# A change to a kernel

A Trainium2 kernel in raw Bass. Each change is traced through the code before it is run; then its result is given, and at the end why.

## The inputs

From the reference program:

~~~python
D_MODEL = 1024
BATCH = 1
SEQ = 512
DEPTH = 2
HEAD_DIM = 64
ROPE_DIMS = HEAD_DIM // 4
ROPE_THETA = 500000.0
Q_BLOCK = 128
CONV_W = 3
CONV_WIDTH = 512
DIFF_HEADS = 4
DIFF_V_DIM = 2 * HEAD_DIM
NSA_HEADS = 8
NSA_GROUPS = 2
NSA_HPG = NSA_HEADS // NSA_GROUPS
CMP_BLOCK = 32
CMP_STRIDE = 16
SEL_BLOCK = 64
SEL_TOPK = 16
N_LOCAL_SEL = 2
WINDOW = 512
PHI_HIDDEN = 128
BRANCH_WIDTH = 512
N_BRANCHES = 3
D_FF = 2816
ALPHA = (2 * DEPTH) ** 0.25
BETA = (8 * DEPTH) ** -0.25
LN_EPS = 1e-5
NEG = -1e30
BIG = 1e30
COL_SIZES = (CONV_WIDTH, CONV_WIDTH, CONV_WIDTH,
             DIFF_HEADS * 2 * HEAD_DIM, DIFF_HEADS * 2 * HEAD_DIM, DIFF_HEADS * DIFF_V_DIM,
             NSA_HEADS * HEAD_DIM, 6 * NSA_GROUPS * HEAD_DIM, N_BRANCHES * NSA_HEADS,
             N_BRANCHES * D_MODEL)
D_IN = sum(COL_SIZES)
SPLIT_POINTS = tuple(int(c) for c in np.cumsum(COL_SIZES)[:-1])
N_MIXERS = 2
N_A_LAYERS = (DEPTH + 1) // 2
N_B_LAYERS = DEPTH // 2
RMS_EPS = 1e-6
def setup_inputs(seed=0):
    out = dict(first_inputs(seed))
    for name, value in second_inputs(seed + 1).items():
        if name != "x":
            out[name + "_2"] = value
    return out
def setup_inputs(seed=0):
    import zlib
    import numpy as np
    out = dict(_drawn_inputs(seed))
    spreads = {}
    factors = {'diff_lambda': 2.957,
     'diff_subln': 6.569,
     'ffn_conv_b': 3.234,
     'a_gate_b_2': 8.0,
     'b_w1_2': 8.0,
     'b_w2_2': 8.0,
     'b_a0_2': 3.055,
     'b_a1_2': 3.023,
     'b_a2_2': 3.154,
     'b_gn_b_2': 8.0,
     'nsa_cmp_pos': 4.416,
     'a_conv_b_2': 3.256,
     'a_b_out_2': 3.48}
    for name, (base, spread) in spreads.items():
        noise = np.random.default_rng([zlib.crc32(name.encode()), seed]).standard_normal(out[name].shape)
        drawn = base * np.exp(spread * noise) if base else spread * noise
        out[name] = __import__('jax').numpy.asarray(drawn.astype(out[name].dtype))
    for name, factor in factors.items():
        out[name] = (out[name] * factor).astype(out[name].dtype)
    return out
~~~

## The kernel

This version passes the check below. Parts that the changes do not touch are left out, as marked.

~~~python
import concourse.bass as bass
from concourse import mybir
from concourse.alu_op_type import AluOpType as ALU
from contextlib import ExitStack
import math
import numpy as np
F32 = mybir.dt.float32
F32R = mybir.dt.float32r
ACT = mybir.ActivationFunctionType
AXX = mybir.AxisListType.X
P = 128
S = 512
D = 1024
KT = D // P
ST = S // P
DEPTH = 2
HD = 64
DH = 4
NH = 8
NG = 2
HPG = NH // NG
CMP_BLOCK, CMP_STRIDE = 32, 16
NCMP = (S - CMP_BLOCK) // CMP_STRIDE + 1
DFF = 2816
FT = DFF // P
ALPHA = (2 * DEPTH) ** 0.25
LN_EPS = 1e-5
NEG = -1e30
SCALE = HD ** -0.5
RING = 4
CHUNK = 8 * P
C_Z, C_DV, C_VSG, C_PHI, C_MERGE, C_WO, C_UP, C_DOWN = 28, 4, 4, 4, 36, 8, 2 * FT, 24
B_Z = 0
B_VSG = B_Z + C_Z
B_PHI = B_VSG + C_VSG
B_DV = B_PHI + C_PHI
B_MERGE = B_DV + C_DV
B_WO = B_MERGE + C_MERGE
B_UP = B_WO + C_WO
# ... lines 40 to 45 stand in the diff
def rot_bank(r):
    return 4 + r % 4 if r < R_NQ else 6 + r % 2
VSG_N = 2 * P + 3 * NH
PCOL = {}
_at = 0
for _name, _n in (("conv_a", 12), ("subln", 1), ("ln1_g", 8), ("ln1_b", 8), ("ln2_g", 8), ("ln2_b", 8),
                  ("up_w", 2 * FT * 3), ("up_b", 2 * FT), ("pos", 2 * CMP_BLOCK), ("phi_w2k", P), ("phi_w2v", HD),
                  ("lam", 4 * HD), ("lam_init", 1), ("lam_keep", 1)):
    PCOL[_name] = (_at, _n)
    _at += _n
NPAR = _at
CCOL = {}
_at = 0
for _name, _n in (("ident", P), ("rot", P), ("maskneg", P), ("mean", P), ("cmask", ST * NCMP),
                  ("cvalid", ST * NCMP), ("cos", S), ("sin", S), ("eps", 1)):
    CCOL[_name] = (_at, _n)
    _at += _n
NCST = _at
S2 = 256
MH, MT = 4, 2
MEM_TURNED = (6, 4, 4, 4)
F2T = 4 * KT
RMS_EPS, GN_EPS = 1e-6, 64e-5
LRU_C = 8.0
K0 = math.exp(-0.5)
RC = S // P
QU = 4
RU = RC * KT * 2 // QU
SUB = 32
C_LRU_IN, C_LRU_GATE, C_LRU_OUT = 16, 4, 8
C_RKV, C_LORA, C_RWO = 24, 4, 8
C_MQ, C_MK, C_MV, C_MO = 8, 8, 8, 8
HALF = F2T // 2
C_HUP, C_HDN = HALF, 2 * KT
B_MFF = C_MQ + C_MK + C_MV + C_MO
C_TAIL = B_MFF + 2 * (C_HUP + C_HDN)
B_LRU = DEPTH * CPL
B_TAIL0 = B_LRU + C_LRU_IN + C_LRU_GATE + C_LRU_OUT
B_RWKV = B_TAIL0 + C_TAIL
B_LORA = B_RWKV + KT
B_V = B_LORA + C_LORA
B_R = B_V + KT
B_RWO = B_R + KT
B_TAIL1 = B_RWO + C_RWO
N_CHUNKS = B_TAIL1 + C_TAIL
SPLIT_RUNS = ((B_LRU, C_LRU_IN), (B_LRU + C_LRU_IN + C_LRU_GATE, C_LRU_OUT + C_TAIL),
              (B_TAIL1 - C_RWO, C_RWO + C_TAIL))
SPL = CPL - C_PHI
def n_split(c):
    if c < CPL:
        return c if c <= B_PHI else c - C_PHI
    return DEPTH * SPL + sum(min(max(c - b, 0), n) for b, n in SPLIT_RUNS)
HI0 = KT
SRC = {n: KT * i for i, n in enumerate(("lru_in", "lru_out", "q0", "o0", "up0", "rwo", "q1", "o1", "up1"))}
NHR = D // HD
P2COL = {}
_at = 0
for _name, _n in (("ln", 2 * 6 * KT), ("mem_norm", KT), ("conv_w", 4 * KT), ("conv_b", KT), ("b_in", 2 * KT),
                  ("gate_b", 2 * KT), ("lam", KT), ("b_out", KT), ("mu", 6 * KT), ("w0", KT), ("a0", KT), ("k_k", KT),
                  ("k_a", KT), ("r_k", KT), ("gn_g", KT), ("gn_b", KT), ("rms_eps", 1), ("gn_eps", 1)):
    P2COL[_name] = (_at, _n)
    _at += _n
NPAR2 = _at
C2COL = {}
# ... lines 110 to 114 left out
UNITS = [("diff", qi, hp) for qi in range(ST) for hp in range(DH // 2)] + \
        [(b, qi, w) for b in (0, 1) for qi in range(ST) for w in range(HPG // 2)]
# ... lines 117 to 126 left out
def build(nc, a, out, stop=None):
    ctx = ExitStack()
    with ctx:
# ... lines 130 to 133 left out
        ps = ctx.enter_context(nc.psum_tensor("ps", [P, 8, 512], F32))
# ... lines 135 to 158 left out
        NB = NG * NCMP
# ... lines 160 to 180 left out
        VSG = sb("VSG", [P, ST, VSG_N])
# ... lines 182 to 187 left out
        H = sb("PHI", [P, 2, NG, NCMP])
        KCC = sb("KCC", [P, 32])
        VCC = sb("VCC", [32, NG, HD])
        CS = sb("CS", [P, ST, NH, NCMP])
# ... lines 192 to 210 left out
        tokc = sem("tokc")
# ... lines 212 to 216 left out
        cs_step = sem("cs_step")
# ... lines 218 to 255 left out
        YC_ADD = LE[:].rearrange("p a b c t -> p (a b c t)")[:, 0:HPG * HD]
# ... lines 257 to 265 left out
        CSF = CS[:].rearrange("p t h n -> p (t h n)")
# ... lines 267 to 366 left out
        def _(pe):
# ... lines 368 to 416 left out
            def tokens(split, j, part, n):
                pe.wait_ge(w_lo, split + 1)
                for t in range(ST):
                    for e in range(2):
                        k, c = 2 * part + e, slice(t * P, t * P + P)
                        ins = three(ps[:, t, 0:n], XH[:, k, c], XL[:, k, c], RH[:, j, e * 512:e * 512 + n],
                                    RL[:, j, e * 512:e * 512 + n], k == 0, k == KT - 1)
                ins.then_inc(used, 1)
            def shift(l, i):
                pe.wait_ge(ln["dve"], (l * 2 + i) * 3 + LN_FIRST)
                mm(ps[:, 4, :], cst("mean"), X[:, 0, :], start=True, stop=True).then_inc(ln["sums"], 1)
            def sums(l, i):
                at = l * 2 + i
                pe.wait_ge(ln["dve"], at * LN_DVE + LN_SUM)
                mm(ps[:, 4, :], cst("mean"), RS[:], start=True, stop=False)
                pe.wait_ge(ln["qadd"], at * (KT - 3) + KT - 3)
                mm(ps[:, 5, :], cst("mean"), QSUM, start=True, stop=False)
            def sums_of(l, i, n):
                at, last = l * 2 + i, n == KT - 1
                pe.wait_ge(ln["xc"], at * KT + n + 1)
                ins = mm(ps[:, 4, :], cst("mean"), X[:, n, :], start=False, stop=last)
                if last:
                    ins.then_inc(ln["sums"], 1)
                pe.wait_ge(ln["act"], at * LN_ACT + n + 1)
                ins = mm(ps[:, 5, :], cst("mean"), SQ[n % 2], start=False, stop=last)
                if last:
                    ins.then_inc(ln["sums"], 1)
            def scores(l, u):
                kind, qi, which = UNITS[u]
                W = (qi + 1) * P
                if u > 0:
                    pe.wait_ge(at_exp, l * NU + u)
                for m in ((0, 1, 2, 3) if kind == "diff" else (0, 2, 1, 3)):
                    if kind == "diff":
                        h, o = 2 * which + m // 2, (m % 2) * HD
                        q, k = Z[o:o + HD, Z_DQ + h, qi * P:W], Z[o:o + HD, Z_DK + h, 0:W]
                    else:
                        o, r = (m // 2) * HD, 2 * which + m % 2
                        q, k = Z[o:o + HD, Z_NQ + r, qi * P:W], Z[o:o + HD, Z_KS + kind, 0:W]
                    mm(ps[:, m, 0:W], q, k, start=True, stop=False)
                for m in range(4):
                    ins = mm(ps[:, m, qi * P:W], CONST_R[:, 0:P], CONST_R[:, P:2 * P], start=False, stop=True)
                ins.then_inc(at_sc, 1)
            def turn(l, u, i):
                kind, qi, which = UNITS[u]
                t = HEADS_BEFORE[u] + i
                if i == 0:
                    if kind == "diff":
                        pe.wait_ge(at_comb, l * (NU // 3) + u + 1)
                    else:
                        pe.wait_ge(at_exp, l * NU + u + 1)
                if i >= 2:
                    pe.wait_ge(at_pta, l * 2 * NU + 2 * u + i - 1)
                elif U_CS <= u < U_SEL:
                    pe.wait_ge(cs_pt, l * ST + u - U_CS + 1)
                elif u > U_SEL:
                    pe.wait_ge(at_ptd, l * 2 * (NU - U_SEL) + 2 * (u - 1 - U_SEL) + i + 1)
                elif u > 0:
                    pe.wait_ge(at_pta, l * 2 * NU + 2 * (u - 1) + i + 1)
                m = 2 * i if kind == "diff" else i
                for kb in range(qi + 1):
                    ins = nc.tensor.transpose(ps[:, 4 + t % 2, kb * P:kb * P + P],
                                              PROB[:, (u % 2) * 4 + m, kb * P:kb * P + P], cst("ident"))
                ins.then_inc(at_tr, 1)
            def values(l, u, i):
                kind, qi, which = UNITS[u]
# ... lines 483 to 489 stand in the diff
                        pe.wait_ge(at_out, l * NU + u)
                if i < 2:
                    pe.wait_ge(at_pta, l * 2 * NU + 2 * u + i + 1)
                else:
                    pe.wait_ge(at_ptd, l * 2 * (NU - U_SEL) + 2 * (u - U_SEL) + i - 1)
                for kb in range(qi + 1):
                    if kind == "diff":
                        h = 2 * which + i
                        o, v = ps[:, 6, i * P:i * P + P], DV[:, kb, h * P:h * P + P]
                    else:
                        c = kind * P + (i // 2) * HD
                        o, v = ps[:, 6, i * HD:i * HD + HD], VSG[:, kb, c:c + HD]
                    ins = mm(o, PT[:, t % 4, kb * P:kb * P + P], v, start=(kb == 0), stop=(kb == qi))
                ins.then_inc(at_av, 1)
            for l in range(DEPTH):
                Q = l * (CPL // RING)
                W0 = l * SPL
                first_quad(W0, 0, XH, XL, x_ready, l * 16, 2, (zc, l * C_Z), 2 if l == 0 else RING - 1)
                with pe.Fori(1, Z_DQ // RING) as i:
                    for j in range(RING):
                        pe.wait_ge(zc, l * C_Z + i * RING + (j + 1))
                        product(W0 + i * RING + j, j, j, XH, XL)
                def rotate(r0, r1):
                    for r in range(r0, r1):
                        if r > R_NQ:
                            pe.wait_ge(rope, l * NR + r - 1)
                        elif r >= 4:
                            pe.wait_ge(rope, l * NR + r - 3)
                        mm(ps[:, rot_bank(r), :], cst("rot"), Z[:, ROPE_TILES[r], :], start=True, stop=True).then_inc(rot, 1)
                pe.wait_ge(cst_in, 16)
                pe.wait_ge(const_r, 1)
                for q in range(Z_DQ // RING, C_Z // RING):
                    for j in range(RING):
                        pe.wait_ge(zc, l * C_Z + q * RING + (j + 1))
                        product(W0 + q * RING + j, j, j, XH, XL)
                    if Z_DQ // RING < q < C_Z // RING - 1:
# ... lines 526 to 535 stand in the diff
                    kv, j = c // 2, (B_PHI + c) % RING
                    arrived(Q + (B_PHI + c) // RING, j)
                    for e in range(8):
                        ins = mm(ps[0:NB, 4 + kv, 0:P], BLK[:, kv, c % 2, e, :], w(j, e),
                                 start=(c % 2 == 0 and e == 0), stop=(c % 2 == 1 and e == 7))
                    ins.then_inc(used, 1)
                rotate(R_NQ + 2, NR)
                pe.wait_ge(tokc, l * 8 + 4)
                for j in range(2):
                    tokens(W0 + n_split(B_DV + j), j, j, DH * P)
                pe.wait_ge(rope, l * NR + NR)
                pe.wait_ge(cmp_step, l * 6 + 2)
                for kv in range(2):
                    ins = nc.tensor.transpose(ps[:, 6, kv * NB:kv * NB + NB], HB[:, kv, :], cst("ident")[0:NB, 0:NB])
                ins.then_inc(cmp_step, 1)
                tokens(W0 + n_split(B_DV + 2), 2, 2, DH * P)
                pe.wait_ge(cmp_step, l * 6 + 4)
                for g in range(NG):
                    mm(ps[:, 4, g * 32:g * 32 + NCMP], par("phi_w2k"), H[:, 0, g, :], start=True, stop=True)
                    ins = mm(ps[0:NCMP, 5, g * HD:g * HD + HD], H[:, 1, g, :], par("phi_w2v"), start=True, stop=True)
                ins.then_inc(cmp_step, 1)
                tokens(W0 + n_split(B_DV + 3), 3, 3, DH * P)
                pe.wait_ge(cmp_step, l * 6 + 6)
                for qi in range(ST):
                    for g in range(NG):
                        for r in range(HPG):
# ... lines 562 to 572 stand in the diff
                    ins.then_inc(cs_tr, 1)
                def values_cs(u, qi):
                    pe.wait_ge(cs_pt, l * ST + qi + 1)
                    pe.wait_ge(at_out, l * NU + u)
                    for h in range(NH):
                        e = SCR[0:NCMP, qi % 2 * 2 + h // 4, (h % 4) * P:(h % 4) * P + P]
                        ins = mm(ps[:, 6, h * HD:h * HD + HD], e, VCC[0:NCMP, h // HPG, :], start=True, stop=True)
                    ins.then_inc(cs_av, 1)
                for u in range(NU):
                    if u + 1 < NU:
                        scores(l, u + 1)
# ... lines 584 to 590 stand in the diff
                    if U_CS <= u < U_SEL:
                        values_cs(u, u - U_CS)
                    n = HEADS_OF[u]
                    turn(l, u, 0)
                    for i in range(n):
                        if i + 1 < n:
                            turn(l, u, i + 1)
                        values(l, u, i)
                pe.wait_ge(yb_step, l * 4 + 4)
                for c in range(4):
                    for t in range(ST):
                        ins = nc.tensor.transpose(ps[:, c, t * P:t * P + P], YB[:, t, c, :], cst("ident"))
                    ins.then_inc(ytr, 1)
                pe.wait_ge(at_out, l * NU + NU)
                pe.wait_ge(sg, l * NGATE + NGATE)
                for c in range(4):
                    for t in range(ST):
                        ins = nc.tensor.transpose(ps[:, 4 + c, t * P:t * P + P],
                                                  YC[:, t, 2 * c:2 * c + 2, :].rearrange("p h d -> p (h d)"), cst("ident"))
                    ins.then_inc(ytr, 1)
                def branch(b, p, c):
                    pe.wait_ge(w_lo, W0 + (n_split(B_BR) + c + 1))
                    for e in range(2):
                        n = 2 * p + e
                        pe.wait_ge(mg, l * 24 + b * 8 + n + 1)
                        for k in range(4):
                            ins = three(ps[:, n % 4, :], wh(c % RING, e * 4 + k), wl(c % RING, e * 4 + k),
                                        YH[b * 4 + k], YLs[b * 4 + k], k == 0, k == 3)
                    ins.then_inc(used, 1)
                pe.wait_ge(y_lo, l * Y_N + 8)
                for b in range(3):
                    if b == 2:
                        pe.wait_ge(y_lo, l * Y_N + 12)
                    for p in range(4):
                        branch(b, p, 4 * b + p)
                first_quad(W0 + n_split(B_WO), 0, MR, ML, y_lo, l * Y_N + 12, 1, (mg, l * 24 + 24), skewed=True)
                shift(l, 0)
                for j in range(RING):
                    pe.wait_ge(x1pre, l * RING + RING + (j + 1))
                    product(W0 + (n_split(B_WO) + RING + j), j, j, MR, ML)
                sums(l, 0)
                sums_of(l, 0, KT - 2)
                sums_of(l, 0, KT - 1)
                first_quad(W0 + n_split(B_UP), 0, XH, XL, x1, l * KT, 1, (up_c, l * C_UP))
                with pe.Fori(1, C_UP // RING) as i:
                    for j in range(RING):
                        pe.wait_ge(up_c, l * C_UP + i * RING + (j + 1))
                        product(W0 + i * RING + (n_split(B_UP) + j), j, j, XH, XL)
                for i in range(2):
                    if i == 1:
                        shift(l, 1)
                    for n in range(4):
                        pe.wait_ge(up_c, l * C_UP + C_UP + n + 1)
                        pe.wait_ge(x2pre, l * RING + (i * RING + n + 1))
                        last = i == 1 and n == RING - 1
                        if last:
                            sums(l, 1)
                        for c in range(3):
                            f = 3 * n + c
                            pe.wait_ge(up_h, l * FT + min(8 * c + 8, FT) + 2)
                            pe.wait_ge(w_lo, W0 + (i * 12 + n_split(B_DOWN) + f + 1))
                            for k in range(8 * c, min(8 * c + 8, FT)):
                                if last and k == FT - 2:
                                    sums_of(l, 1, KT - 2)
# ... lines 655 to 953 left out
            def right_side(u, rows, last):
                B, o, n0, t, c = unit(u)
                tokens = slice(t.start + rows.start, t.start + rows.stop)
                for n in range(2):
                    mm(ps[rows, o + n, 0:P], AR[:, 1, n0 + n, tokens], B["sh"][:, n].rearrange("p h i -> p (h i)"), start=True, stop=False)
# ... lines 959 to 1041 left out
        def _(act):
# ... lines 1043 to 1099 left out
            last_slot(0)
            act.wait_ge(cst_in, 16)
            for l in range(DEPTH):
                C, Q = l * CPL, l * (CPL // RING)
                act.wait_ge(x_ready, l * 16 + 16)
                act.dma_start(PAR[:], a["par"][l]).then_inc(par_in, 16)
                for j in range(RING):
                    act.wait_ge(used, C + j + 1)
                    if j:
                        ahead(Q, j)
                    av(Z[:, j, :], ps[:, j, :], ACT.Copy).then_inc(zc, 1)
                with act.Fori(1, Z_NQ // RING) as i:
                    for j in range(RING):
                        act.wait_ge(used, C + i * RING + (j + 1))
                        ahead(Q + i, j)
                        av(Z[:, bass.ds(i * RING + j, 1), :], ps[:, j:j + 1, :], ACT.Copy).then_inc(zc, 1)
                for q, first in ((Z_NQ // RING, Z_KC), (Z_NQ // RING + 1, Z_NQ)):
                    for j in range(RING):
                        act.wait_ge(used, C + q * RING + (j + 1))
                        ahead(Q + q, j)
                        av(Z[:, first + j, :], ps[:, j, :], ACT.Copy).then_inc(zc, 1)
                def passed(c):
                    act.wait_ge(used, C + c + 1)
                    if not B_PHI <= c + 3 < B_DV:
                        round_chunk(Q + (c + 3) // RING, (c + 3) % RING)
                act.wait_ge(rope, l * NR + R_KC + 1)
                for r in range(2):
                    act.dma_start(SWAP[(1 - r) * HD:(1 - r) * HD + HD, :, :], Z[r * HD:r * HD + HD, Z_KC:Z_VC + 1, :]).then_inc(kv_swap, 16)
                for c in range(B_VSG, B_PHI):
                    passed(c)
                for t in range(ST):
                    av(VSG[:, t, :], ps[:, t, 0:VSG_N], ACT.Copy).then_inc(tokc, 1)
                act.wait_ge(tokc, l * 8 + 4)
                av(GSIG[:].rearrange("p t b h -> p t (b h)"), VSG[:, :, 2 * P:VSG_N], ACT.Sigmoid).then_inc(gsig, 1)
                for c in range(B_PHI, B_DV):
                    passed(c)
                for kv in range(2):
                    av(HB[:, kv, :], ps[0:NB, 4 + kv, 0:P], ACT.Gelu).then_inc(cmp_step, 1)
                for c in range(B_DV, B_MERGE):
                    passed(c)
                for t in range(ST):
                    av(DV[:, t, :], ps[:, t, :], ACT.Copy).then_inc(tokc, 1)
                act.wait_ge(lam_step, l * 2 + 1)
                av(LAM[:, 2 * HD + 2:2 * HD + 4], LAM[:, 2 * HD:2 * HD + 2], ACT.Exp).then_inc(lam_step, 1)
                def turned(u):
                    W = (UNITS[u][1] + 1) * P
                    for i in range(2):
                        t = HEADS_BEFORE[u] + i
                        act.wait_ge(at_tr, l * NHEADS + t + 1)
                        if t >= 4:
                            act.wait_ge(at_av, l * NHEADS + t - 3)
                        av(PT[:, t % 4, 0:W], ps[:, 4 + t % 2, 0:W], ACT.Copy).then_inc(at_pta, 1)
                def exps(u):
                    W = (UNITS[u][1] + 1) * P
                    act.wait_ge(at_max, l * NU + u + 1)
                    if u >= 2:
                        act.wait_ge(at_av, l * NHEADS + HEADS_BEFORE[u - 1])
                    for m in range(4):
                        ins = av(PROB[:, (u % 2) * 4 + m, 0:W], ps[:, m, 0:W], ACT.Exp, bias=AM[:, u % 2, 1, m:m + 1],
                                 scale=SCALE, accum_out=AM[:, u % 2, 2, m:m + 1])
                    ins.then_inc(at_exp, 1)
                def gate(g):
                    act.wait_ge(used, C + B_MERGE + g + 1)
# ... lines 1163 to 1169 stand in the diff
                        qi = u - U_CS
                        act.wait_ge(cs_tr, l * ST + qi + 1)
                        if qi >= 2:
                            act.wait_ge(cs_av, l * ST + qi - 1)
                        av(SCR[0:NCMP, 2 * (qi % 2):2 * (qi % 2) + 2, :], ps[0:NCMP, 4:6, :], ACT.Copy).then_inc(cs_pt, 1)
                    if u + 1 < NU:
                        exps(u + 1)
                    turned(u)
                    gate(u)
                    if u == U_SEL + 3:
                        act.wait_ge(at_out, l * NU + U_SEL)
                        av(SCR[:, 0:4, :], YB.rearrange("p t h d -> p t (h d)"), ACT.Square).then_inc(yb_step, 1)
                        for c in range(4):
                            av(YH[c], Y[:, c, :], ACT.Copy).then_inc(y_hi, 1)
                    if u == U_SEL + 5:
                        act.wait_ge(yb_step, l * 4 + 2)
                        av(MS[:, 1, :], MS[:, 0, :], ACT.Sqrt, bias=cst("eps"), scale=1.0 / P).then_inc(yb_step, 1)
                for c in range(8):
                    act.wait_ge(ytr, l * 8 + c + 1)
                    kw = {"scale": LAM[:, 2 * HD + 6:2 * HD + 7]} if c < 4 else {}
                    av(YH[4 + c], ps[:, c, :], ACT.Copy, **kw).then_inc(y_hi, 1)
                def merged_high(*tiles):
                    for n in tiles:
                        act.wait_ge(mg, l * 24 + 4 + 16 + n + 1)
                        av(MR[n], M[n], ACT.Copy).then_inc(y_hi, 1)
                for c in range(12):
                    act.wait_ge(used, C + B_BR + c + 1)
                    ahead(Q + (B_BR + c) // RING, c % RING)
                    if c >= 9:
                        merged_high(2 * (c - 9), 2 * (c - 9) + 1)
                last_slot(Q + B_WO // RING)
                merged_high(6, 7)
                for c in range(C_WO):
                    act.wait_ge(used, C + B_WO + c + 1)
                    if c >= RING:
                        squared(l, 0, c)
                    if c:
                        ahead(Q + (B_WO + c) // RING, c % RING)
                    if c == RING - 1:
                        for n in range(RING):
                            squared(l, 0, n)
                layer_norm(l, 0, "ln1_b", Q + B_UP // RING)
                def up(i, first):
                    for e in range(2):
                        act.wait_ge(up_h, l * FT + i * 2 + (e + 1))
                        for v in range(2):
                            j = 2 * e + v
                            act.wait_ge(used, C + B_UP + i * RING + (j + 1))
                            if j or not first:
                                ahead(Q + B_UP // RING + i, j)
                            f = i * 2 + (e + v * FT)
                            av(T1[:, j, :], ps[:, j, :], ACT.Identity, bias=PAR[:, bass.ds(f + PCOL["up_b"][0], 1)],
                               scale=PAR[:, bass.ds(f + (PCOL["up_w"][0] + 2 * 2 * FT), 1)]).then_inc(up_a, 1)
                        act.wait_ge(up_c, l * C_UP + i * RING + (2 * e + 5))
                        av(T1[:, 4 + e, :], T1[:, 2 * e, :], ACT.Gelu).then_inc(up_g, 1)
                up(0, True)
                with act.Fori(1, C_UP // RING) as i:
                    up(i, False)
                for c in range(C_DOWN):
                    act.wait_ge(used, C + (B_DOWN + c + 1))
                    if c % 3 == 2 and c // 3 >= RING:
                        squared(l, 1, c // 3)
                    ahead(Q + (B_DOWN + c) // RING, c % RING)
# ... lines 1233 to 1629 left out
        def _(dve):
# ... lines 1631 to 1705 left out
            def maxima(l, u):
                W = (UNITS[u][1] + 1) * P
                dve.wait_ge(at_sc, l * NU + u + 1)
                v.tensor_reduce(AM[:, u % 2, 0, :], ps[:, 0:4, 0:W], AXX, ALU.max)
                dve.drain()
                ts(AM[:, u % 2, 1, :], AM[:, u % 2, 0, :], -SCALE, None, ALU.mult).then_inc(at_max, 1)
# ... lines 1712 to 1731 left out
            def unit_heads(t, w):
                return t.rearrange("p (g w r) -> p w g r", g=NG, w=HPG // 2)[:, w]
# ... lines 1734 to 1741 left out
            def outputs(l, u):
# ... lines 1743 to 1747 left out
                else:
                    o = YC_ADD.rearrange("p (h d) -> p h d", h=HPG)
                    tt(o, ps[:, 6, 0:HPG * HD].rearrange("p (h d) -> p h d", h=HPG),
                       AM[:, u % 2, 3, :].unsqueeze(2).to_broadcast([P, HPG, HD]), ALU.mult)
                    dve.drain()
                    y = YC[:, qi].rearrange("p (g w r) d -> p w g (r d)", g=NG, w=HPG // 2)[:, which]
                    tt(y, y, YC_ADD.rearrange("p (g e) -> p g e", g=NG), ALU.add).then_inc(at_out, 1)
            for n in range(KT):
                dve.wait_ge(src_hi, n + 1)
                remainder(XL[:, n, :], X[:, n, :], XHF[:, n, :], x_ready, 2)
            dve.wait_ge(cst_in, 16)
            v.tensor_copy(CONST_R[:, 0:P], cst("ident"))
            v.tensor_copy(CONST_R[:, P:2 * P], cst("maskneg")).then_inc(const_r, 1)
            for l in range(DEPTH):
                C = l * CPL
                dve.wait_ge(par_in, l * 16 + 16)
                lam4 = par("lam").rearrange("p (a b d) -> p a b d", a=2, b=2)
                tt(LAM[:, 0:2 * HD].rearrange("p (a d) -> p a d", a=2), lam4[:, :, 0, :], lam4[:, :, 1, :], ALU.mult)
                dve.drain()
                v.tensor_reduce(LAM[:, 2 * HD:2 * HD + 2], LAM[:, 0:2 * HD].rearrange("p (a d) -> p a d", a=2), AXX, ALU.add).then_inc(lam_step, 1)
                ts(LAM[:, 2 * HD + 6:2 * HD + 7], par("subln"), par("lam_keep"), None, ALU.mult)
                dve.wait_ge(zc, l * C_Z + 4 + Z_DQ)
                for c in range(4):
                    tt(SCR[:, 4 + c, :], Z[:, Z_AC + c, :], Z[:, Z_AV + c, :], ALU.mult)
                dve.drain()
                for c in range(4):
                    ts(Y[:, c, :], SCR[:, 4 + c, :], par("conv_a", 8 + c, 1), None, ALU.mult)
                for k in (1, 0):
                    dve.drain()
                    for c in range(4):
                        y = Y[:, c, 2 - k:S]
                        stt(y, SCR[:, 4 + c, 0:S - 2 + k], par("conv_a", 4 * k + c, 1), y, ALU.mult, ALU.add)
                dve.drain()
                for c in range(4):
                    tt(Y[:, c, :], Y[:, c, :], Z[:, Z_AB + c, :], ALU.mult)
                dve.drain()
                def turn(first, end):
                    for r in range(first, end):
                        t = ROPE_TILES[r]
                        dve.wait_ge(rot, l * NR + r + 1)
                        tt(SCR[:, 4 + r % 2, :], ps[:, rot_bank(r), :], cst("sin"), ALU.mult)
                        tt(Z[:, t, :], Z[:, t, :], cst("cos"), ALU.mult)
                        dve.drain()
                        tt(Z[:, t, :], Z[:, t, :], SCR[:, 4 + r % 2, :], ALU.add).then_inc(rope, 1)
                turn(0, R_NQ)
                dve.wait_ge(kv_swap, l * 32 + 32)
                for kv in range(2):
                    for half in range(2):
                        p0 = PCOL["pos"][0] + kv * CMP_BLOCK + half * CMP_STRIDE
                        for g in range(NG):
                            for odd in range(2):
                                r = slice(odd * HD, odd * HD + HD)
                                src = Z[r, Z_KC + kv, :] if g == odd else SWAP[r, kv, :]
                                src = src.rearrange("p (n e two) -> p n e two", e=8, two=2)[:, half:half + NCMP, :, odd]
                                pos = PAR[r, p0 + odd:p0 + CMP_STRIDE:2].unsqueeze(1).to_broadcast([HD, NCMP, 8])
                                ins = tt(BLK[r, kv, half, :, g * NCMP:g * NCMP + NCMP].rearrange("p e n -> p n e"), src, pos, ALU.add)
                ins.then_inc(cmpin, 1)
                turn(R_NQ, NR)
                dve.wait_ge(cmp_step, l * 6 + 3)
                v.tensor_copy(H[:], ps[:, 6, 0:2 * NB].rearrange("p (a g n) -> p a g n", a=2, g=NG)).then_inc(cmp_step, 1)
                dve.wait_ge(cmp_step, l * 6 + 5)
                for g in range(NG):
                    o = g * HD
                    v.tensor_copy(KCC[o:o + HD, 0:NCMP], ps[o:o + HD, 4, g * 32:g * 32 + NCMP])
                v.tensor_copy(VCC[0:NCMP, :, :], ps[0:NCMP, 5, 0:NG * HD].rearrange("p (g d) -> p g d", g=NG)).then_inc(cmp_step, 1)
                dve.wait_ge(lam_step, l * 2 + 2)
# ... lines 1814 to 1835 stand in the diff
                        ins = tt(CS[:, qi], CS[:, qi], cv[:, qi].unsqueeze(1).to_broadcast([P, NH, NCMP]), ALU.mult)
                    ins.then_inc(cs_step, 1)
                    v.reciprocal(CM[:, 2, :], CM[:, 1, :])
                    dve.drain()
                    dve.wait_ge(gsig, l + 1)
                    c2, c3 = [CM[:, i, :].rearrange("p (t h) -> p t h", t=ST) for i in (2, 3)]
                    tt(c3, c2, GSIG[:, :, 0, :], ALU.mult)
                def compressed_output(qi):
                    dve.wait_ge(cs_av, l * ST + qi + 1)
                    tt(YC[:, qi], ps[:, 6, :].rearrange("p (h d) -> p h d", h=NH),
                       CM[:, 3, qi * NH:qi * NH + NH].unsqueeze(2).to_broadcast([P, NH, HD]), ALU.mult).then_inc(cs_out, 1)
                compressed_sums()
                for u in range(NU):
                    factors(l, u)
                    if u + 1 < NU:
                        maxima(l, u + 1)
                    if U_CS <= u < U_SEL:
                        compressed_output(u - U_CS)
                    turned(l, u)
                    outputs(l, u)
                    if u == U_SEL + 4:
                        dve.wait_ge(yb_step, l * 4 + 1)
                        v.tensor_reduce(MS[:, 0, :], SCR[:, 0:4, :].rearrange("p t (h d) -> p (t h) d", h=DH), AXX, ALU.add).then_inc(yb_step, 1)
                        for c in range(4):
                            dve.wait_ge(y_hi, l * Y_N + c + 1)
                            remainder(YLs[c], Y[:, c, :], YH[c].bitcast(F32), y_lo)
                    if u == U_SEL + 6:
                        dve.wait_ge(yb_step, l * 4 + 3)
                        v.reciprocal(MS[:, 1, :], MS[:, 1, :])
                        dve.drain()
                        ybf = YB.rearrange("p t h d -> p (t h) d")
                        tt(ybf, ybf, MS[:, 1, :].unsqueeze(2).to_broadcast([P, ST * DH, P]), ALU.mult).then_inc(yb_step, 1)
                for c in range(8):
                    dve.wait_ge(y_hi, l * Y_N + 4 + c + 1)
                    hi = YH[4 + c].bitcast(F32)
                    if c < 4:
                        stt(YLs[4 + c], ps[:, c, :], LAM[:, 2 * HD + 6:2 * HD + 7], hi, ALU.mult, ALU.subtract).then_inc(y_lo, 1)
                    else:
                        remainder(YLs[4 + c], ps[:, c, :], hi, y_lo)
                def merged_low(n):
                    dve.wait_ge(y_hi, l * Y_N + 12 + n + 1)
                    remainder(ML[n], M[n], MR[n].bitcast(F32), y_lo)
                for b in range(3):
                    for n in range(KT):
                        if b == 2 and n >= 4:
                            merged_low(n - 4)
                        g = GATES[b * KT + n]
                        dve.wait_ge(sg, l * NGATE + b * KT + n + 1)
                        dve.wait_ge(used, C + B_BR + b * 4 + n // 2 + 1)
                        ins = tt(g, g, ps[:, n % 4, :], ALU.mult)
                        if b > 0:
                            dve.drain()
                            ins = tt(M[n], M[n], g, ALU.add)
                        ins.then_inc(mg, 1)
                for n in range(4, KT):
                    merged_low(n)
                whole_residual(l, 0, C + B_WO, 1, x1pre)
                layer_norm(l, 0, "ln1_g", "ln1_b", x1, 1)
                with dve.Fori(0, C_UP // RING) as i:
                    for e in range(2):
                        for b in range(2):
                            j = 2 * e + b
                            dve.wait_ge(up_a, l * C_UP + i * RING + (j + 1))
                            f = i * 2 + (e + b * FT)
# ... lines 1900 to 1959 left out
            def tail(l):
# ... lines 1961 to 1976 left out
                for qi in range(ST):
# ... lines 1978 to 1983 left out
                    tt(p, p, AM[:, qi % 2, 3, :].unsqueeze(2).to_broadcast([P, MH, S2]), ALU.mult).then_inc(m_p, 1)
# ... lines 1985 to 2112 left out
            def heads_channels():
                own = cst("ident")[0:NHR, 0:NHR].unsqueeze(2).to_broadcast([NHR, NHR, HD])
# ... lines 2115 to 2124 left out
            def decay(n):
# ... lines 2126 to 2130 left out
                v.tensor_copy(MID[:, 0:2, n, :], t4[:, :, P // 2 - 1].unsqueeze(1).to_broadcast([P, 2, RC]))
                tt(MID[:, 2, n, :], t4[:, :, P - 1], t4[:, :, P // 2 - 1], ALU.subtract)
                tt(N[:, n, :].rearrange("p (c t) -> p c t", c=RC), t4, t4[:, :, P // 2 - 1:P // 2].to_broadcast([P, RC, P]),
# ... lines 2134 to 2167 left out
            def solve(i, first, end):
                m = SOLVE[:, i]
                for s in range(first, end):
# ... lines 2171 to 2175 left out
                    tt(t, m[:, s, s + 1:SUB].unsqueeze(2).to_broadcast([P, rows, cols]),
                       m[:, s, 0:cols].unsqueeze(1).to_broadcast([P, rows, cols]), ALU.mult)
# ... lines 2178 to 2197 left out
            def masked(u, bank, ready, mask, dst, done):
                B, o, n0, t, c = unit(u)
                dve.wait_ge(rw[ready], u + 1)
                m = cst2(mask).rearrange("p (a t) -> p a t", a=2).unsqueeze(1).to_broadcast([P, 2, 2, P])
# ... lines 2202 to 2204 left out
            def per_head(t):
                return t.unsqueeze(2).to_broadcast([P, QU, HD])
# ... lines 2207 to 2237 left out
            def state(u):
# ... lines 2239 to 2249 left out
                tt(st, st, MID[:, 2, n0:n0 + 2, c:c + 1].to_broadcast([P, 2, HD]), ALU.mult).then_inc(rw["st"], 1)
            def state_in(u):
                B, o, n0, t, c = unit(u)
                for h in range(2):
                    rows = slice(h * HD, h * HD + HD)
                    ins = tt(B["sh"][rows, :, h, :], STATE[rows, n0:n0 + 2, :], MID[rows, 1, n0:n0 + 2, c:c + 1].to_broadcast([HD, 2, HD]), ALU.mult)
# ... lines 2256 to 2288 left out
        def _(pool):
# ... lines 2290 to 2296 left out
            for l in range(DEPTH):
                W0 = l * SPL
                remainders(W0, B_PHI // RING)
                remainders(W0 + n_split(B_DV), (CPL - B_DV) // RING)
            for first, n in SPLIT_RUNS[:2]:
                remainders(n_split(first), n // RING)
            for n in range(KT):
                pool.wait_ge(rw["ext"], n + 1)
                d = STAGE[:, n % 2].rearrange("p c h t -> p (c h) t")
                nc.gpsimd.tensor_tensor(d, d, cst2("upper").unsqueeze(1).to_broadcast([P, 2 * RC, SUB]), ALU.mult).then_inc(rw["cut"], 1)
            pool.wait_ge(rw["hat"], KT)
            nc.gpsimd.memset(X0, 0.0)
            nc.gpsimd.tensor_copy(ZI, cst("ident").unsqueeze(1).to_broadcast([P, QU, P]))
# ... lines 2310 to 2312 left out
            for u in range(RU):
# ... lines 2314 to 2318 left out
                for b in range(P // SUB):
                    rows = slice(b * SUB, b * SUB + SUB)
                    ins = nc.gpsimd.tensor_tensor(X0[rows, :, rows], DIAG[c][rows, h:h + QU, :],
                                                  cst2("lower")[rows].unsqueeze(1).to_broadcast([SUB, QU, SUB]), ALU.mult)
# ... lines 2323 to 2342 left out
def first_weights(i, l):
    w = i["w_in"][l]
    col = lambda s, n: w[:, s:s + n]
    q = col(3072, 512).reshape(D, NG, HPG, HD).transpose(0, 2, 1, 3).reshape(D, 512)
# ... lines 2347 to 2414 left out
def constants():
# ... lines 2416 to 2428 left out
    valid = (np.arange(NCMP) * CMP_STRIDE + CMP_BLOCK - 1)[None, None, :] <= t
# ... lines 2430 to 2454 left out
~~~

## The check

Each version is built for the chip and then run in the instruction-level simulator with its race detector on. The run must end, and the outputs must be finite and agree with the reference within bounds. A version can fail by a data race, a semaphore race, a deadlock, NaN or inf, wrong values, a read of memory that it has not written, or a refusal by the build. The simulator fills memory that was never written with NaN and refuses most reads of bytes that still belong to an earlier tile.

## Change 1, to the kernel above

~~~diff
--- before.py
+++ after.py
@@ -40,6 +40,7 @@
 B_DOWN = B_UP + C_UP
 CPL = B_DOWN + C_DOWN
 Z_AB, Z_AC, Z_AV, Z_DQ, Z_DK, Z_NQ, Z_KC, Z_VC, Z_KS, Z_KW = 0, 4, 8, 12, 16, 20, 24, 25, 26, 27
+CS_STEPS = 5
 ROPE_TILES = list(range(Z_DQ, Z_NQ)) + [Z_KC, Z_KS, Z_KW] + list(range(Z_NQ, Z_KC))
 NR = len(ROPE_TILES)
 R_KC, R_NQ = ROPE_TILES.index(Z_KC), ROPE_TILES.index(Z_NQ)
@@ -483,7 +484,7 @@
                 t = HEADS_BEFORE[u] + i
                 if i == 0:
                     if u == 0:
-                        pe.wait_ge(cs_step, l * 4 + 2)
+                        pe.wait_ge(cs_step, l * CS_STEPS + 2)
                     elif U_CS <= u < U_SEL:
                         pe.wait_ge(cs_out, l * ST + u - U_CS + 1)
                     else:
@@ -526,10 +527,9 @@
                         rotate((q - 1) * RING - Z_DQ, q * RING - Z_DQ)
                 rotate(R_KC, R_NQ)
                 pe.wait_ge(zc, l * C_Z + C_Z + 4)
-                tokens(W0 + B_VSG, 0, 0, VSG_N)
+                for j in range(RING):
+                    tokens(W0 + (B_VSG + j), j, j, VSG_N)
                 rotate(R_NQ, R_NQ + 2)
-                for j in range(1, RING):
-                    tokens(W0 + (B_VSG + j), j, j, VSG_N)
                 pe.wait_ge(rope, l * NR + R_NQ)
                 pe.wait_ge(cmpin, l + 1)
                 for c in range(C_PHI):
@@ -562,11 +562,12 @@
                             c = qi * P + r * 32
                             ins = mm(ps[:, 6 + g, c:c + NCMP], Z[g * HD:g * HD + HD, Z_NQ + r, qi * P:qi * P + P],
                                      KCC[g * HD:g * HD + HD, 0:NCMP], start=True, stop=True)
+                    if qi == 2:
+                        pe.wait_ge(tokc, l * 8 + 8)
+                        scores(l, 0)
                 ins.then_inc(cs_step, 1)
-                pe.wait_ge(tokc, l * 8 + 8)
-                scores(l, 0)
                 def turn_cs(u, qi):
-                    pe.wait_ge(cs_step, l * 4 + 4)
+                    pe.wait_ge(cs_step, l * CS_STEPS + 5)
                     pe.wait_ge(at_pta, l * 2 * NU + 2 * u)
                     for h in range(NH):
                         ins = nc.tensor.transpose(ps[0:NCMP, 4 + h // 4, (h % 4) * P:(h % 4) * P + P], CS[:, qi, h, :], cst("ident"))
@@ -584,7 +585,7 @@
                     if U_CS <= u < U_SEL:
                         turn_cs(u, u - U_CS)
                     if u == 0:
-                        pe.wait_ge(cs_step, l * 4 + 2)
+                        pe.wait_ge(cs_step, l * CS_STEPS + 2)
                     else:
                         pe.wait_ge(sg, l * NGATE + u)
                     product(W0 + (n_split(B_MERGE) + u), u % RING, 7, XH, XL)
@@ -1163,7 +1164,7 @@
                     ahead(Q + (B_MERGE + g) // RING, g % RING)
                     av(GATES[g], ps[:, 7, :], ACT.Sigmoid).then_inc(sg, 1)
                 exps(0)
-                act.wait_ge(cs_step, l * 4 + 2)
+                act.wait_ge(cs_step, l * CS_STEPS + 3)
                 av(CS[:], CS[:], ACT.Exp, scale=SCALE).then_inc(cs_step, 1)
                 for u in range(NU):
                     if U_CS <= u < U_SEL:
@@ -1814,22 +1815,23 @@
                 tt(LAM[:, 2 * HD + 4:2 * HD + 5], LAM[:, 2 * HD + 3:2 * HD + 4], LAM[:, 2 * HD + 2:2 * HD + 3], ALU.subtract)
                 dve.drain()
                 tt(LAM[:, 2 * HD + 5:2 * HD + 6], LAM[:, 2 * HD + 4:2 * HD + 5], par("lam_init"), ALU.subtract)
-                dve.wait_ge(cs_step, l * 4 + 1)
+                maxima(l, 0)
+                dve.wait_ge(cs_step, l * CS_STEPS + 1)
                 cm = cst("cmask").rearrange("p (t n) -> p t n", t=ST)
                 cv = cst("cvalid").rearrange("p (t n) -> p t n", t=ST)
                 for qi in range(ST):
                     for g in range(NG):
-                        tt(CS[:, qi, g * HPG:g * HPG + HPG, :],
-                           ps[:, 6 + g, qi * P:qi * P + P].rearrange("p (h n) -> p h n", h=HPG)[:, :, 0:NCMP],
-                           cm[:, qi].unsqueeze(1).to_broadcast([P, HPG, NCMP]), ALU.add)
+                        ins = tt(CS[:, qi, g * HPG:g * HPG + HPG, :],
+                                 ps[:, 6 + g, qi * P:qi * P + P].rearrange("p (h n) -> p h n", h=HPG)[:, :, 0:NCMP],
+                                 cm[:, qi].unsqueeze(1).to_broadcast([P, HPG, NCMP]), ALU.add)
+                ins.then_inc(cs_step, 1)
                 dve.drain()
                 csf = CS[:].rearrange("p t h n -> p (t h) n")
                 v.tensor_reduce(CM[:, 0, :], csf, AXX, ALU.max)
                 dve.drain()
                 tt(csf, csf, CM[:, 0, :].unsqueeze(2).to_broadcast([P, ST * NH, NCMP]), ALU.subtract).then_inc(cs_step, 1)
-                maxima(l, 0)
                 def compressed_sums():
-                    dve.wait_ge(cs_step, l * 4 + 3)
+                    dve.wait_ge(cs_step, l * CS_STEPS + 4)
                     v.tensor_reduce(CM[:, 1, :], csf, AXX, ALU.add)
                     dve.drain()
                     for qi in range(ST):
~~~

### Trace

1. The hunks in order.
 - Constant: adds `CS_STEPS = 5`, the stride per layer of `cs_step`.
 - `values`, u == 0: the guard on bank 6 becomes `l * CS_STEPS + 2`.
 - PE: all four `tokens(W0 + (B_VSG + j), ...)` (banks 0-3, RH/RL slots 0-3, `w_lo`, `used`) now run before `rotate(R_NQ, R_NQ + 2)` (banks 7 and 6, `rot`, `rope`).
 - PE: `wait_ge(tokc, l*8+8)` and `scores(l, 0)` move into the compressed-score loop after qi == 2. `turn_cs` waits for `+5`.
 - PE: `product` into bank 7 at u == 0 waits for `l * CS_STEPS + 2`.
 - ACT: the exponential of CS waits for `+3`.
 - DVE: `maxima(l, 0)` moves before the `cs_step` wait, a new increment sits on the last CS add, and `compressed_sums` waits for `+4`.

2. Count of `cs_step` per layer.
 - PE gives 1 on the last compressed matmul, DVE 2 on the last add out of banks 6 and 7, and DVE 3 on `tt(csf, csf, ...subtract)`.
 - ACT gives 4 on the exponential, and DVE 5 on the `cvalid` multiply in `compressed_sums`.
 - Is that last increment a single one? Its `ins.then_inc(cs_step, 1)` is one level outside the multiply, after the qi loop. It counts once.
 - The total is 5, equal to the stride. Layer 0 ends at 5 and layer 1's waits are 6, 7, 8, 9, 10.

3. Does each wait name the right event?
 - DVE `+1` is the PE scores. PE `+2` is DVE having read banks 6 and 7.
 - ACT `+3` is the subtraction. `compressed_sums` `+4` is the exponential. `turn_cs` `+5` is the masked CS.
 - All five match. A leftover `l * 4` would matter in layer 1, but every printed `cs_step` wait has the new stride.

4. Can different increments meet a wait?
 - PE's 1 precedes DVE's wait for 1, then come 2 and 3 on DVE's strict FIFO with a drain between them.
 - ACT waits for 3 before giving 4, and DVE waits for 4 before giving 5.
 - PE's first increment of layer 1 follows its own `turn_cs` waits for 5 in layer 0. The chain is total, so no value is ambiguous.

5. Is `+2` enough for bank 6 and bank 7?
 - The adds run qi 0..3 and g 0..1. The last is qi=3, g=1 on bank 7. The last bank 6 read is the instruction before it.
 - The Trainium skill's PSUM page says the VectorE queue is strict FIFO and that an engine-attached increment fires on completion. The increment at the end of the adds therefore covers the earlier reads.
 - `values(l,0,0)` writing bank 6 and `product(..., 7, ...)` need only these reads gone, not the subtraction, which touches CS and CM in SBUF.

6. The moved `scores(l, 0)`.
 - The body for qi=0,1,2 issues 8 matmuls each into banks 6 and 7. After qi=2 PE waits for `tokc` 8 and writes banks 0-3, columns 0:128, because unit 0 has qi=0. Then qi=3 issues 8 more.
 - Which `ins` carries `cs_step`? `scores` has its own local `ins`. The outer `ins` is the matmul of qi=3, g=1, r=3, so the increment stays at the true end.
 - Are banks 0-3 free? Their last reader is ACT's `av(DV[:, t, :], ps[:, t, :])`, the fourth of which makes `tokc` l*8+8.
 - Z is final after `rope` `l*NR+NR`, waited for before the `cmp_step` transposes. `const_r` was waited for earlier.
 - Accumulation groups: each of banks 0-3 opens with start=True and closes with the mask matmul. The interleaved compressed matmuls lie in banks 6 and 7 and are start/stop singles, so no zero region is shared.

7. `maxima(l, 0)` before the `cs_step` wait: a cycle?
 - It needs `at_sc` l*NU+1, given by `scores(l,0)`, which needs `tokc` 8.
 - ACT gives that before its `lam_step` wait, and `cmp_step` 6 comes from DVE's VCC copy, which is earlier in DVE's order. Nothing waits on DVE's later work.
 - ACT `exps(0)` needs `at_max`, now earlier. ACT then waits for `cs_step` 3, which DVE reaches after PE finishes qi=3. `scores(l,1)` needs `at_exp` 1 from `exps(0)`. No loop.
 - While DVE reduces banks 0-3, PE may be writing banks 6 and 7 for qi=3. These are different banks, hence no collision.
 - DVE then reads banks 6 and 7 only after `cs_step` 1. PE's next writer to banks 0-3, `scores(l,1)`, waits for `at_exp`, which follows both `maxima` and ACT's reads.
 - AM: the reduce writes AM[:,0,0], a drain follows, and `ts` reads it. The LAM value written just before is unrelated.

8. The moved `tokens`.
 - ROPE_TILES holds 8 + 3 + 4 = 15 entries, so R_KC=8 and R_NQ=11. `rotate(8,11)` uses banks 4, 5, 6. Then the tokens use banks 0-3, r=11 uses bank 7, and r=12 uses bank 6.
 - r=11 waits for `rope` 8, so r=7 of bank 7 is consumed. r=12 waits for `rope` 11, so r=10 of bank 6 is consumed. After the phi matmuls, r=13 waits for 12 and r=14 for 13. All sit in the same relative order as before.
 - Banks 0-3 are freed by `zc` C_Z+4 before the first token chunk. All four chunks accumulate (k=0 starts, k=7 stops) and ACT copies VSG only after `passed(31)`. The rotations that used to sit inside this group were in other banks, so removing them changes nothing in it.

9. Does the new order starve a chunk of weights?
 - Chunk 31 needs ACT `passed(28)`, which needs `used` of chunk 28 and runs after ACT's wait for `rope` R_KC+1 = 9.
 - `rope` 9 needs rotation r=8, already issued in `rotate(R_KC, R_NQ)`. DVE's `turn(0, R_NQ)` does not need r=11.
 - ACT's two `kv_swap` DMAs have no wait after them on ACT. The pool's `remainders(W0, B_PHI // RING)` covers chunks 0-31. Chunks 28-30 are rounded up to three ahead by the preceding ACT steps; the body of `ahead` is left out.
 - DVE's next waits, `kv_swap` and then `rot` 12, are met later by ACT and by `rotate(11,13)`, which waits only for `rope` 8 and 11. No cycle.

10. PE then waits for `rope` 11 and `cmpin` before the phi matmuls in banks 4 and 5. DVE can give `cmpin` without r=11, since it precedes `turn(R_NQ, NR)`. Order intact.

11. No fault emerges. The riskiest new access is unit 0's value matmul into bank 6 and the merge product into bank 7 on the earlier count 2. It is closed by the new `ins.then_inc(cs_step, 1)` after the last PSUM read. Next is the early `scores(l, 0)`, closed by `pe.wait_ge(tokc, l * 8 + 8)` moving with it. The forecast is that the version passes.

Verdict before the run: it passes the check (chance of passing: 91 in 100).

### Result

The version passed the check.

## Why change 1 passed

A near version failed with a data race:

~~~text
PsumBankConflict: PSUM bank conflict (core 0): DVE READ(ps) and the earlier PE WRITE(ps) both use PSUM bank 6, partitions 0-31, and nothing orders them: the earlier instruction is PE instruction #953 and engine DVE is only synchronized with PE instructions through #925.
Prior Instruction I-1135 :  PE Matmult out=[dt.float32@ps_set+3552:[[4096, 128], [1, 31]]] in=[dt.float32@KCC_set:[[32, 64], [1, 31]], dt.float32@Z_54_set+12160:[[14336, 64], [1, 128]]] start_tensor_calc=True stop_tensor_calc=True tile_size=(64, 128) tile_position=(0, 0) 
[cut]
~~~

From that version to this one (the hunks that bear on the fault; 5 others are left out):

~~~diff
--- before.py
+++ after.py
@@ -563,10 +563,10 @@
                             ins = mm(ps[:, 6 + g, c:c + NCMP], Z[g * HD:g * HD + HD, Z_NQ + r, qi * P:qi * P + P],
                                      KCC[g * HD:g * HD + HD, 0:NCMP], start=True, stop=True)
-                    ins.then_inc(cs_step, 1)
                     if qi == 2:
                         pe.wait_ge(tokc, l * 8 + 8)
                         scores(l, 0)
+                ins.then_inc(cs_step, 1)
                 def turn_cs(u, qi):
-                    pe.wait_ge(cs_step, l * CS_STEPS + 8)
+                    pe.wait_ge(cs_step, l * CS_STEPS + 5)
                     pe.wait_ge(at_pta, l * 2 * NU + 2 * u)
                     for h in range(NH):
@@ -1816,10 +1816,9 @@
                 dve.drain()
                 tt(LAM[:, 2 * HD + 5:2 * HD + 6], LAM[:, 2 * HD + 4:2 * HD + 5], par("lam_init"), ALU.subtract)
+                maxima(l, 0)
+                dve.wait_ge(cs_step, l * CS_STEPS + 1)
                 cm = cst("cmask").rearrange("p (t n) -> p t n", t=ST)
                 cv = cst("cvalid").rearrange("p (t n) -> p t n", t=ST)
                 for qi in range(ST):
-                    if qi == 3:
-                        maxima(l, 0)
-                    dve.wait_ge(cs_step, l * CS_STEPS + qi + 1)
                     for g in range(NG):
                         ins = tt(CS[:, qi, g * HPG:g * HPG + HPG, :],
~~~

The place most easily broken is the hand-over of banks 6 and 7. PE writes all four `qi` slices of compressed scores into them, and DVE reads the same two banks.

Here `ins.then_inc(cs_step, 1)` stands after the whole `qi` loop. DVE meets `dve.wait_ge(cs_step, l * CS_STEPS + 1)` before its first add, so no PE score write remains when DVE reads.

The near version incremented inside the loop, and DVE waited for `l * CS_STEPS + qi + 1`. DVE could then read slice 0 while PE wrote later slices of the same bank.

The message fits. Offset 3552 is 6·512 + 480, and 480 = 3·128 + 3·32, so the write is `qi` 3, `r` 3, with `KCC` from the first 64 partitions, `g` 0. Counting matmuls back from #953 gives 4 to the end of `scores`, 8 for `scores`, then 8 each for `qi` 2 and 1. That lands on #925, the last of `qi` 0. The DVE read is therefore likely the `qi` 0 add.

Disjoint columns do not help. The PSUM skill page states that two engines on one bank and quadrant collide whatever the address, and the message applies that rule by bank and quadrant: it names bank 6, partitions 0-31. On a chip the near version risks that error and wrong reads; this was not run.

The trace in hindsight. The forecast was right. Step 6 decided it by placing the increment on the matmul of `qi` 3, `g` 1, `r` 3. Step 7 added that DVE "reads banks 6 and 7 only after `cs_step` 1". Step 5 correctly closed the opposite direction, PE reusing both banks after count 2. The recount of `cs_step` gives 5 per layer, and `R_KC` 8 and `R_NQ` 11 hold. The body of `ahead` in step 9 was left out; the run ended, so chunks 28 to 30 did arrive in the simulator. The final step ranked the later reuse of banks 6 and 7 as riskiest, while the near version failed on the earlier score writes against DVE's reads.

To carry over. When a producer loop over PSUM and its reader move between one increment per slice and one for the whole loop, check which bank the later slices use: a per-slice count protects only that slice and the earlier ones, while the collision rule covers the whole bank and quadrant.
